# A change to a kernel

A Trainium2 kernel in Tile for eight cores. Each change is traced through the code before it is run; then its result is given, and at the end why.

## The inputs

From the reference program:

~~~python
D_MODEL = 1024
BATCH = 1
SEQ = 256
DEPTH = 2
GRID_W = 64
CTX_LEN = 256
N_MOD = 9
D_FF = 2816
NA_HEADS = 8
NA_HEAD_DIM = 64
NA_WIDTH = NA_HEADS * NA_HEAD_DIM
NA_KH = 8
NA_KW = 16
POOL_WINDOWS = (2, 4, 8, 16)
POOL_GROUPS = len(POOL_WINDOWS)
POOL_WIDTH = D_MODEL - NA_WIDTH
POOL_GROUP_DIM = POOL_WIDTH // POOL_GROUPS
EVEN_IN_WIDTH = 3 * NA_WIDTH + POOL_WIDTH
EVEN_MIX_WIDTH = NA_WIDTH + POOL_WIDTH
CONV_WIDTH = D_MODEL
CONV_K = 3
N_EVEN = (DEPTH + 1) // 2
N_ODD = DEPTH // 2
RMS_EPS = 1e-6
NEG_INF = -1e30
kernel_name = "hybrid_natten_pool_shortconv_dit"
_drawn_inputs = setup_float32
def setup_float32(seed: int = 0) -> dict:
    key = jax.random.key(0)
    ks = jax.random.split(key, 18)
    D = D_MODEL
    def nrm(k, shape, s):
        return jax.random.normal(k, shape, jnp.float32) * s
    return {
        "x": nrm(ks[0], (BATCH, SEQ, D), 1.0),
        "c": nrm(ks[1], (BATCH, D), 1.0),
        "ctx": nrm(ks[2], (BATCH, CTX_LEN, D), 1.0),
        "c_ctx": nrm(ks[3], (D,), 1.0),
        "mod_w": nrm(ks[4], (DEPTH, D, N_MOD * D), 0.5 * D ** -0.5),
        "mod_b": nrm(ks[5], (DEPTH, N_MOD * D), 0.01),
        "norm_g": 1.0 + nrm(ks[6], (DEPTH, 3, D), 0.02),
        "ffn_w13": nrm(ks[7], (DEPTH, 2, D, 2 * D_FF), D ** -0.5),
        "ffn_w2": nrm(ks[8], (DEPTH, 2, D_FF, D), D_FF ** -0.5),
        "even_w_in": nrm(ks[9], (N_EVEN, D, EVEN_IN_WIDTH), D ** -0.5),
        "even_w_out": nrm(ks[10], (N_EVEN, EVEN_MIX_WIDTH, D), EVEN_MIX_WIDTH ** -0.5),
        "na_rpb": nrm(ks[11], (N_EVEN, NA_HEADS, 2 * NA_KH - 1, 2 * NA_KW - 1), 0.1),
        "pool_w": nrm(ks[12], (N_EVEN, POOL_GROUPS, POOL_GROUP_DIM, POOL_GROUP_DIM), POOL_GROUP_DIM ** -0.5),
        "pool_scale": 1.0 + nrm(ks[13], (N_EVEN, POOL_WIDTH), 0.1),
        "conv_w_in": nrm(ks[14], (N_ODD, D, 3 * CONV_WIDTH), D ** -0.5),
        "conv_w": nrm(ks[15], (N_ODD, CONV_K, CONV_WIDTH), CONV_K ** -0.5),
        "conv_w_out": nrm(ks[16], (N_ODD, CONV_WIDTH, D), CONV_WIDTH ** -0.5),
        "final_g": 1.0 + nrm(ks[17], (D,), 0.02),
    }
def setup_float32(seed=0):
    import zlib
    import numpy as np
    out = dict(_drawn_inputs(seed))
    spreads = {}
    factors = {'mod_b': 3.06, 'norm_g': 3.816, 'na_rpb': 8.0, 'final_g': 2.892}
    for name, (base, spread) in spreads.items():
        noise = np.random.default_rng([zlib.crc32(name.encode()), seed]).standard_normal(out[name].shape)
        drawn = base * np.exp(spread * noise) if base else spread * noise
        out[name] = jnp.asarray(drawn.astype(out[name].dtype))
    for name, factor in factors.items():
        out[name] = (out[name] * factor).astype(out[name].dtype)
    return out
def setup_inputs():
    return {k: jnp.asarray(v).astype(jnp.bfloat16) for k, v in setup_float32(0).items()}
~~~

## The kernel

This version passes the check below.

~~~python
import numpy as np
import ml_dtypes
from concourse import bass, mybir
BF = mybir.dt.bfloat16
F32 = mybir.dt.float32
FP = mybir.dt.float16
I32 = mybir.dt.int32
ACT = mybir.ActivationFunctionType
ALU = mybir.AluOpType
AX = mybir.AxisListType
ALL = ("core_a", "core_b", "hbm")
EPS = 1e-6
NEG = -1e30
HID = 352
RA, RB, RC = -3.334410949664985, 4.997395048512424, 0.37551865
MW = [128, 128, 96]
def input_shard_spec():
    return {
        "ffn_w2": (None, None, ALL, None),
        "na_rpb": (None, ALL, None, None),
        "pool_w": (None, ("core_a", "core_b"), "hbm", None),
        "pool_scale": (None, ("core_a", "core_b")),
        "conv_w": (None, None, ALL),
        "conv_w_out": (None, ALL, None),
    }
def _consts():
    ident = np.eye(128, dtype=np.float32)
    anti = ident[::-1]
    sel = np.zeros((128, 16), np.float32)
    sel[np.arange(128), np.arange(128) % 16] = 1.0
    c = np.arange(64)
    start = np.clip(c - 8, 0, 48)
    ok = (c[None, :] >= start[:, None]) & (c[None, :] < start[:, None] + 16)
    m = np.where(ok, 0.0, NEG).astype(np.float32)
    mask = np.zeros((128, 4, 64), np.float32)
    for p in range(128):
        mask[p] = m[63 - (p % 64)][None]
    a = np.zeros((4, 256, 256), np.float32)
    t = np.arange(256)
    for g, w in enumerate((2, 4, 8, 16)):
        lo = np.clip(t - w // 2, 0, 256)
        hi = np.clip(t - w // 2 + w, 0, 256)
        for i in range(256):
            a[g, lo[i]:hi[i], i] = 1.0 / (hi[i] - lo[i])
            a[g, i, i] -= 1.0
    left = np.float64(np.float32(EPS))
    epsm = np.zeros((128, 128), np.float32)
    for p in range(4):
        epsm[p] = np.float32(ml_dtypes.bfloat16(left))
        left -= np.float64(epsm[p, 0])
    base = np.concatenate([ident, anti, sel, epsm, mask.reshape(128, 256)], axis=1)
    return base.astype(ml_dtypes.bfloat16), a.astype(ml_dtypes.bfloat16)
def kernel(tc, ins, outs):
    nc = tc.nc
    out = outs[0]
    V, S, G, T, Q = nc.vector, nc.scalar, nc.gpsimd, nc.tensor, nc.sync
    pid = Q.partition_id()
    base_np, pool_np = _consts()
    base_c = nc.inline_tensor(base_np, name="base_const")
    pool_c = nc.inline_tensor(pool_np, name="pool_const")
    scr = nc.dram_tensor("rpb_scratch", [7, 128], BF)
    with (
        tc.sbuf_pool(name="wp", bufs=1) as wp,
        tc.sbuf_pool(name="mwp", bufs=2) as mwp,
        tc.sbuf_pool(name="cm", bufs=1) as cm,
        tc.sbuf_pool(name="wk", bufs=2) as wk,
        tc.psum_pool(name="ps", bufs=1) as pp,
    ):
        rcv = [cm.tile([128, 1024], BF, name=f"rcv{i}") for i in range(8)]
        hnb = [cm.tile([128, 8, 8, 16], FP, name=f"hn{i}") for i in range(10)]
        mdr = [cm.tile([128, 24, 2], F32, name=f"mdr{i}") for i in range(6)]
        fin = [cm.tile([128, 1024], BF, name=f"fin{i}") for i in range(2)]
        shared = [t[:] for t in rcv + hnb + mdr + fin]
        groups = [list(range(8))]
        engines = {mybir.EngineType.PE, mybir.EngineType.DVE, mybir.EngineType.Activation,
                   mybir.EngineType.Pool, mybir.EngineType.SP}
        with tc.manual_schedule(engines=engines), tc.collective(replica_groups=groups, shared_outs=shared, sems=38) as cc:
            nsem = [0]
            def bcast(dst, src, **kw):
                sem = cc.sems[nsem[0]]
                nsem[0] += 1
                inc = cc.remote_dma_broadcast_einops(dst, src, remote_sem=sem, **kw)
                cc.wait_inc(sem, inc, acquire=[dst])
            def psum(tag, shape, dt=F32):
                return pp.tile(shape, dt, name="ps_" + tag, tag=tag)
            base = cm.tile([128, 656], BF, name="base")
            rowsA = wk.tile([16, 128], BF, name="rowsA", bufs=1)
            S.dma_start(out=base[:], in_=base_c[:])
            Q.dma_start(out=rowsA[0:8, :], in_=ins["c"][0].rearrange("(k p) -> k p", p=128))
            Q.dma_start(out=rowsA[8:16, :], in_=ins["c_ctx"][:].rearrange("(k p) -> k p", p=128))
            ident, anti, sel = base[:, 0:128], base[:, 128:256], base[:, 256:272]
            epsm, maskc = base[:, 272:400], base[:, 400:656]
            mwt = {}
            def load_mw(l, g):
                t = mwp.tile([128, 8, 384], BF, name="mw", tag="mw")
                v = ins["mod_w"][l].rearrange("(k p) n -> p k n", p=128)
                mwt[l, g] = t
                return [Q.dma_start(out=t[:], in_=v[:, :, bass.ds(pid * 384 + 3072 * g, 384)])]
            def after(inst, *loads):
                for load in loads:
                    for d in load():
                        tc.add_manual_dep(
                            d.ins, inst.ins.name,
                            mybir.DependencyInfo(mybir.DependencyClass.Sync, mybir.DependencyReason.DATA),
                            reason="load window")
            load_mw(0, 0)
            xin = wk.tile([64, 1024], BF, name="xin", bufs=1)
            for c4 in range(4):
                src = ins["x"] if c4 < 2 else ins["ctx"]
                Q.dma_start(out=xin[16 * c4:16 * c4 + 16, :],
                            in_=src[0, bass.ds(pid * 16 + 128 * (c4 % 2), 16), :])
            rowsB = wk.tile([128, 128], BF, name="rowsB", bufs=1)
            S.dma_start(out=rowsB[0:72, :], in_=ins["mod_b"][0].rearrange("(k p) -> k p", p=128))
            S.dma_start(out=rowsB[72:120, :], in_=ins["norm_g"].rearrange("l g (k p) -> (l g k) p", p=128))
            S.dma_start(out=rowsB[120:128, :], in_=ins["final_g"][:].rearrange("(k p) -> k p", p=128))
            rowsC = wk.tile([76, 128], BF, name="rowsC", bufs=1)
            S.dma_start(out=rowsC[0:72, :], in_=ins["mod_b"][1].rearrange("(k p) -> k p", p=128))
            S.dma_start(out=rowsC[72:75, :], in_=ins["conv_w"][0])
            S.dma_start(out=rowsC[75:76, :], in_=ins["pool_scale"][:, :])
            rrow = wk.tile([7, 128], BF, name="rrow", bufs=1)
            V.memset(rrow[:], 0.0)
            S.dma_start(out=rrow[:, 48:79], in_=ins["na_rpb"][0, 0, 4:11, :])
            S.dma_start(out=scr[:, :], in_=rrow[:])
            braw = wk.tile([128, 2, 4, 64], BF, name="braw", bufs=1)
            for i in range(2):
                for r2 in range(2):
                    S.dma_start(out=braw[64 * r2:64 * r2 + 64, i],
                                in_=bass.AP(scr, (2 - 2 * i + r2) * 128, [[1, 64], [128, 4], [1, 64]]))
            w13t, w2t = {}, {}
            def load_ffn(l, i):
                t = wp.tile([128, 8, 2 * HID], BF, name=f"w13_{l}{i}")
                v = ins["ffn_w13"][l, i].rearrange("(k p) n -> p k n", p=128)
                u = wp.tile([128, 3, 1024], BF, name=f"w2_{l}{i}")
                w = ins["ffn_w2"][l, i]
                w13t[l, i], w2t[l, i] = t, u
                return (
                    lambda: [Q.dma_start(out=t[:, :, 0:HID], in_=v[:, :, bass.ds(pid * HID, HID)])],
                    lambda: [Q.dma_start(out=t[:, :, HID:2 * HID], in_=v[:, :, bass.ds(pid * HID + 2816, HID)])],
                    lambda: [Q.dma_start(out=u[:, 0:2, :], in_=w[0:256].rearrange("(j p) n -> p j n", p=128)),
                             Q.dma_start(out=u[0:96, 2, :], in_=w[256:352])],
                )
            ldf = {(l, i): load_ffn(l, i) for l in range(2) for i in range(2)}
            ev = ins["even_w_in"][0].rearrange("(k p) n -> p k n", p=128)
            wkq = wp.tile([128, 8, 128], BF, name="wkq")
            wvu = wp.tile([128, 8, 128], BF, name="wvu")
            wcomb = wp.tile([128, 1024], BF, name="wcomb")
            wop = wp.tile([128, 1024], BF, name="wop")
            pq = Q.snap(pid // 2)
            pmat = wp.tile([128, 2, 256], BF, name="pmat")
            pw = wp.tile([64, 128], BF, name="pw")
            def load_kq():
                return [Q.dma_start(out=wkq[:, :, 0:64], in_=ev[:, :, bass.ds(pid * 64 + 512, 64)]),
                        Q.dma_start(out=wkq[:, :, 64:128], in_=ev[:, :, bass.ds(pid * 64, 64)])]
            def load_vu():
                return [Q.dma_start(out=wvu[:, :, 0:64], in_=ev[:, :, bass.ds(pid * 64 + 1024, 64)]),
                        Q.dma_start(out=wvu[:, :, 64:128], in_=ev[:, :, bass.ds(pid * 64 + 1536, 64)])]
            def load_eout():
                return [
                    Q.dma_start(out=pw[:], in_=ins["pool_w"][0, 0]),
                    Q.dma_start(out=wop[:], in_=ins["even_w_out"][0, bass.ds(pq * 128 + 512, 128), :]),
                    Q.dma_start(out=wcomb[0:64, :], in_=ins["even_w_out"][0, bass.ds(pid * 64, 64), :]),
                    Q.dma_start(out=pmat[:],
                                in_=pool_c[bass.ds(pq, 1), :, :].rearrange("o (j p) n -> p (o j) n", p=128)),
                ]
            wcv = wp.tile([128, 8, 3, 128], BF, name="wcv")
            cv = ins["conv_w_in"][0].rearrange("(k p) n -> p k n", p=128)
            wco = wp.tile([128, 1024], BF, name="wco")
            def load_cv(j):
                return lambda: [Q.dma_start(out=wcv[:, :, j, :], in_=cv[:, :, bass.ds(pid * 128 + 1024 * j, 128)])]
            def load_wco():
                return [Q.dma_start(out=wco[:], in_=ins["conv_w_out"][0])]
            ones = cm.tile([128, 128], BF, name="ones")
            V.memset(ones[:], 1.0 / 1024.0)
            one1 = cm.tile([128, 64], BF, name="one1")
            V.memset(one1[:], 1.0)
            pA = psum("m", [128, 16], BF)
            T.transpose(pA[:], rowsA[:], ident[0:16, 0:16])
            scf = cm.tile([128, 8, 2], F32, name="scf")
            S.activation(scf[:].rearrange("p k s -> p s k"), pA[:].rearrange("p (s k) -> p s k", s=2), ACT.Silu)
            sc = cm.tile([128, 8, 2, 2], BF, name="sc")
            V.tensor_copy(sc[:, :, 0, :], scf[:])
            V.tensor_tensor(sc[:, :, 1, :], scf[:], sc[:, :, 0, :], ALU.subtract)
            md = {}
            def mods(l, g):
                t = mwt[l, g]
                pm = psum("m", [128, 3, 2, 2])
                for j in range(3):
                    for k in range(8):
                        T.matmul(pm[:, j], lhsT=t[:, k, j * 128:(j + 1) * 128], rhs=sc[:, k],
                                 start=k == 0, stop=k == 7)
                pay = wk.tile([128, 3, 2], F32, name="mpay", tag="mpay")
                r = V.tensor_reduce(pay[:], pm[:].rearrange("p j h s -> p j s h"), AX.X, ALU.add)
                i = l * 3 + g
                bcast(mdr[i][:], pay[:], repeat="R p j s -> S p (R j) s")
                return r
            def mods_in(l, g):
                i = l * 3 + g
                m = cm.tile([128, 24, 2], F32, name=f"md{i}")
                bsrc = (colB if l == 0 else colC)[:, 24 * g:24 * g + 24]
                V.tensor_tensor(m[:], mdr[i][:], bsrc.unsqueeze(2).to_broadcast([128, 24, 2]), ALU.add)
                n = 2 if (l == 0 and g < 2) else 1
                gs = cm.tile([128, 2, 8], F32, name=f"gs{i}")
                for s in range(n):
                    V.scalar_tensor_tensor(gs[:, s, :], m[:, 8:16, s], 1.0, gcol(l, g), ALU.add, ALU.mult)
                gt = cm.tile([128, 2, 8], F32, name=f"gt{i}")
                for s in range(n):
                    V.tensor_scalar(gt[:, s, :], m[:, 16:24, s], 1.0 if g == 1 else 0.5, None, ALU.mult)
                md[l, g] = (gs, m, gt)
            def bk(ap):
                return ap.unsqueeze(2).to_broadcast([128, 8, 16])
            def rstd(v, n):
                y = wk.tile([128, n], F32, name="ny", tag=f"ny{n}")
                V.tensor_scalar(y[:].bitcast(I32), v.bitcast(I32), -0.5, 1597463007.0, ALU.mult, ALU.add)
                a = wk.tile([128, n], F32, name="na", tag=f"na{n}")
                V.tensor_tensor(a[:], y[:], y[:], ALU.mult)
                h = wk.tile([128, n], F32, name="nb", tag=f"nb{n}")
                V.tensor_tensor(h[:], a[:], v, ALU.mult)
                q = wk.tile([128, n], F32, name="nq", tag=f"nq{n}")
                V.scalar_tensor_tensor(q[:], h[:], RA, h[:], ALU.add, ALU.mult)
                r = wk.tile([128, n], F32, name="nr", tag=f"nr{n}")
                V.scalar_tensor_tensor(r[:], q[:], RB, y[:], ALU.add, ALU.mult)
                return r
            nh = [0]
            nr = [0]
            def a2a(ysb):
                i = nr[0] % 8
                nr[0] += 1
                bcast(rcv[i][:], ysb, rearrange="R (S t) d -> S (R t) d")
                return rcv[i]
            class Chain:
                def __init__(self, rc, x_old, gate, name):
                    self.rc, self.x_old, self.gate, self.name = rc, x_old, gate, name
                def res(self, gcols):
                    ps = psum("s", [128, 8, 16])
                    for k in range(8):
                        T.matmul(ps[:, k, :], lhsT=self.rc[:, k * 128:(k + 1) * 128], rhs=sel, start=True, stop=True)
                    t1 = wk.tile([128, 8, 16], F32, name="t1", tag="t1")
                    V.tensor_tensor(t1[:], ps[:], bk(self.gate), ALU.mult)
                    xn = cm.tile([128, 8, 16], F32, name=self.name)
                    V.tensor_tensor(xn[:], t1[:], self.x_old, ALU.add)
                    sq = wk.tile([128, 8, 16], BF, name="sq", tag="sq")
                    S.activation(sq[:], xn[:], ACT.Square)
                    xg = wk.tile([128, 8, 16], F32, name="xg", tag="xg")
                    V.tensor_tensor(xg[:], xn[:], bk(gcols), ALU.mult)
                    self.x, self.sq, self.xg = xn, sq, xg
                def rnorm(self):
                    st = psum("st", [128, 16])
                    T.matmul(st[:], lhsT=epsm, rhs=one1[:, 0:16], start=True, stop=False)
                    for k in range(8):
                        T.matmul(st[:], lhsT=ones[:], rhs=self.sq[:, k, :], start=False, stop=k == 7)
                    return rstd(st[:], 16)
                def norm(self, shift):
                    r = self.rnorm()
                    xr = wk.tile([128, 8, 16], F32, name="xr", tag="xr")
                    V.tensor_tensor(xr[:], self.xg[:], r[:].unsqueeze(1).to_broadcast([128, 8, 16]), ALU.mult)
                    self.z = wk.tile([128, 8, 16], FP, name="z", tag="z", bufs=4)
                    return V.tensor_tensor(self.z[:], xr[:], bk(shift), ALU.add)
                def send(self):
                    return send_hn(self.z[:])
            def send_hn(z):
                i = nh[0] % 10
                nh[0] += 1
                bcast(hnb[i][:], z, repeat="R p k t -> S p R k t")
                return hnb[i]
            def evict_y(y0, y1):
                ysb = wk.tile([128, 1024], BF, name="ysb", tag="ysb", bufs=3)
                S.copy(ysb[:, 0:512], y0[:])
                e = V.tensor_copy(ysb[:, 512:1024], y1[:])
                return e, a2a(ysb[:])
            def ffn(hn, l, i, fill):
                w13, w2 = w13t[l, i], w2t[l, i]
                def at(n):
                    for f in fill.get(n, ()):
                        f()
                hs = []
                for m in range(3):
                    mp = MW[m]
                    ps = psum(f"ab{m}", [128, 2, 128])
                    for ab in range(2):
                        for k in range(8):
                            T.matmul(ps[0:mp, ab, :], lhsT=w13[:, k, ab * HID + m * 128:ab * HID + m * 128 + mp],
                                     rhs=hn[:, :, k, :], start=k == 0, stop=k == 7)
                        if ab == 0:
                            sa = wk.tile([128, 128], F32, name="sa", tag=f"sa{m}")
                            self_i = S.activation(sa[0:mp, :], ps[0:mp, 0, :], ACT.Silu)
                            if m == 0 and "early" in fill:
                                after(self_i, *fill["early"])
                            at(2 * m)
                    h = wk.tile([128, 128], BF, name="h", tag=f"h{m}")
                    V.tensor_tensor(h[0:mp, :], sa[0:mp, :], ps[0:mp, 1, :], ALU.mult)
                    hs.append(h)
                    at(2 * m + 1)
                ysb = wk.tile([128, 1024], BF, name="ysb", tag="ysb", bufs=3)
                for n in range(2):
                    y = psum(f"y{n}", [128, 512])
                    for m in range(3):
                        mp = MW[m]
                        T.matmul(y[:], lhsT=hs[m][0:mp, :], rhs=w2[0:mp, m, n * 512:(n + 1) * 512],
                                 start=m == 0, stop=m == 2)
                    e = S.copy(ysb[:, n * 512:(n + 1) * 512], y[:])
                    if n == 0:
                        at(6)
                if "evict" in fill:
                    after(e, *fill["evict"])
                return a2a(ysb[:])
            pX = psum("y0", [128, 8, 64], BF)
            for k in range(8):
                T.transpose(pX[:, k, :], xin[:, k * 128:(k + 1) * 128], ident[0:64, 0:64])
            xr4 = cm.tile([128, 4, 8, 16], F32, name="xr4")
            V.tensor_copy(xr4[:].rearrange("p c k t -> p k c t"), pX[:].rearrange("p k (c t) -> p k c t", c=4))
            sq4 = wk.tile([128, 4, 8, 16], BF, name="sq4", bufs=1)
            S.activation(sq4[:], xr4[:], ACT.Square)
            ldf[0, 0][0]()
            mi = mods(0, 0)
            after(mi, ldf[0, 0][1])
            st4 = psum("st", [128, 64])
            T.matmul(st4[:], lhsT=epsm, rhs=one1[:], start=True, stop=False)
            for k in range(8):
                T.matmul(st4[:], lhsT=ones[:], rhs=sq4[:, :, k, :], start=False, stop=k == 7)
            pB = psum("y1", [128, 128], BF)
            T.transpose(pB[:], rowsB[:], ident)
            colB = cm.tile([128, 128], F32, name="colB")
            V.tensor_copy(colB[:, 0:72], pB[:, 0:72])
            V.tensor_scalar(colB[:, 72:128], pB[:, 72:128], RC, None, ALU.mult)
            gcol = lambda l, i: colB[:, 72 + (l * 3 + i) * 8:72 + (l * 3 + i) * 8 + 8]
            fg = colB[:, 120:128]
            r4 = rstd(st4[:], 64)
            xn4 = wk.tile([128, 4, 8, 16], F32, name="xn4", bufs=1)
            V.tensor_tensor(xn4[:], xr4[:],
                            r4[:].rearrange("p (c t) -> p c t", c=4).unsqueeze(2).to_broadcast([128, 4, 8, 16]),
                            ALU.mult)
            hn0 = [None] * 4
            mods_in(0, 0)
            gs, m, _ = md[0, 0]
            for c4 in (2, 3, 0, 1):
                s = c4 // 2
                xg = wk.tile([128, 8, 16], F32, name="xg", tag="xg")
                V.tensor_tensor(xg[:], xn4[:, c4], bk(gs[:, s, :]), ALU.mult)
                z = wk.tile([128, 8, 16], FP, name="z", tag="z", bufs=4)
                zi = V.tensor_tensor(z[:], xg[:], bk(m[:, 0:8, s]), ALU.add)
                if c4 == 2:
                    after(zi, ldf[0, 0][2])
                hn0[c4] = send_hn(z[:])
            xres = [xr4[:, c4] for c4 in range(4)]
            pC = psum("y1", [128, 76], BF)
            T.transpose(pC[:], rowsC[:], ident[0:76, 0:76])
            colC = cm.tile([128, 76], F32, name="colC")
            V.tensor_copy(colC[:], pC[:])
            bias = cm.tile([128, 2, 512], BF, name="bias")
            V.memset(bias[:, :, 256:512], 0.0)
            for i in range(2):
                V.tensor_tensor(bias[:, i, 0:256], braw[:, i].rearrange("p a b -> p (a b)"), maskc, ALU.add)
            ch = [None] * 4
            hn1 = [None] * 4
            def R(c, lg):
                return lambda: ch[c].res(md[lg][0][:, c // 2, :])
            def N(c, lg, *loads):
                return lambda: after(ch[c].norm(md[lg][1][:, 0:8, c // 2]), *loads)
            def start_chain(c, rc, lg, tag):
                ch[c] = Chain(rc, xres[c], md[lg][2][:, c // 2, :], f"{tag}_{c}")
            def fold():
                pP = psum("m", [128, 64], BF)
                T.transpose(pP[:], pw[:], ident[0:64, 0:64])
                pwT = wk.tile([128, 64], BF, name="pwT", bufs=1)
                V.tensor_scalar(pwT[:], pP[:], colC[:, 75:76], None, ALU.mult)
                for n in range(2):
                    pW = psum("m", [128, 512])
                    T.matmul(pW[64:128, :], lhsT=pwT[:], rhs=wop[:, n * 512:(n + 1) * 512], start=True, stop=True)
                    S.copy(wcomb[64:128, n * 512:(n + 1) * 512], pW[64:128, :])
            lm = lambda l, g: (lambda: load_mw(l, g))
            L1 = (0, 1)
            rc = ffn(hn0[2], 0, 0, {"early": [lm(0, 1)], "evict": [load_kq, load_vu]})
            start_chain(2, rc, (0, 0), "x1")
            mods(0, 1)
            rc = ffn(hn0[3], 0, 0, {1: [lambda: mods_in(0, 1)], 5: [R(2, L1)], 6: [N(2, L1)], "evict": [load_eout]})
            start_chain(3, rc, (0, 0), "x1")
            hn1[2] = ch[2].send()
            rc = ffn(hn0[0], 0, 0, {5: [R(3, L1)], 6: [N(3, L1)], "evict": [lm(0, 2), ldf[0, 1][0]]})
            start_chain(0, rc, (0, 0), "x1")
            hn1[3] = ch[3].send()
            rc = ffn(hn0[1], 0, 0, {1: [fold], 5: [R(0, L1)], 6: [N(0, L1, ldf[0, 1][1])]})
            start_chain(1, rc, (0, 0), "x1")
            hn1[0] = ch[0].send()
            S.preload_act_table(ACT.Exp)
            kc = cm.tile([64, 4, 128], FP, name="kc")
            vc = cm.tile([128, 4, 64], FP, name="vc")
            qc = cm.tile([64, 2, 128], FP, name="qc")
            uc = cm.tile([128, 2, 64], FP, name="uc")
            order4 = (2, 3, 0, 1)
            def proj_kq(c, tag):
                ps = psum(tag, [64, 2, 128])
                for j in range(2 if c < 2 else 1):
                    for k in range(8):
                        T.matmul(ps[:, j, :], lhsT=wkq[:, k, 64 * j:64 * j + 64], rhs=hn1[c][:, :, k, :],
                                 start=k == 0, stop=k == 7)
                S.copy(kc[:, c, :], ps[:, 0, :])
                if c < 2:
                    V.tensor_scalar(qc[:, c, :], ps[:, 1, :], 0.125, None, ALU.mult)
            identh = cm.tile([128, 128], FP, name="identh")
            V.tensor_copy(identh[:], ident)
            vut = {}
            def proj_vu(c, tag):
                ps = psum(tag, [128, 128])
                n = 128 if c < 2 else 64
                for k in range(8):
                    T.matmul(ps[0:n, :], lhsT=wvu[:, k, 0:n], rhs=hn1[c][:, :, k, :], start=k == 0, stop=k == 7)
                vut[c] = wk.tile([128, 128], FP, name="vut", tag="vut")
                V.tensor_copy(vut[c][0:n], ps[0:n])
            def trans_vu(c, tag):
                n = 128 if c < 2 else 64
                pv = psum(tag, [128, 128], FP)
                T.transpose(pv[:, 0:n], vut[c][0:n], identh[0:n, 0:n])
                V.tensor_copy(vc[:, c, :], pv[:, 0:64])
                if c < 2:
                    V.tensor_copy(uc[:, c, :], pv[:, 64:128])
            proj_kq(2, "ab0")
            proj_vu(2, "ab1")
            proj_kq(3, "ab0")
            proj_vu(3, "ab1")
            trans_vu(2, "ab2")
            trans_vu(3, "ab2")
            R(1, L1)()
            mods(0, 2)
            N(1, L1, ldf[0, 1][2])()
            hn1[1] = ch[1].send()
            proj_kq(0, "ab0")
            proj_vu(0, "ab1")
            trans_vu(0, "ab2")
            mods_in(0, 2)
            sps = [psum(f"y{i}", [128, 512]) for i in range(2)]
            for i in range(2):
                T.matmul(sps[i][:], lhsT=anti, rhs=bias[:, i, :], start=True, stop=False)
            T.matmul(sps[0][:, 256:512], lhsT=qc[:, 0, :], rhs=kc[:, 2:4].rearrange("p c t -> p (c t)"),
                     start=False, stop=False)
            T.matmul(sps[0][:, 0:128], lhsT=qc[:, 0, :], rhs=kc[:, 0, :], start=False, stop=False)
            proj_kq(1, "ab0")
            T.matmul(sps[0][:, 128:256], lhsT=qc[:, 0, :], rhs=kc[:, 1, :], start=False, stop=True)
            T.matmul(sps[1][:, 256:512], lhsT=qc[:, 1, :], rhs=kc[:, 2:4].rearrange("p c t -> p (c t)"),
                     start=False, stop=False)
            T.matmul(sps[1][:, 0:256], lhsT=qc[:, 1, :], rhs=kc[:, 0:2].rearrange("p c t -> p (c t)"),
                     start=False, stop=True)
            proj_vu(1, "ab1")
            trans_vu(1, "ab0")
            mix = cm.tile([128, 256], BF, name="mix")
            pd = psum("ab2", [128, 256])
            for j in range(2):
                T.matmul(pd[64:128, :], lhsT=uc[:, j, :], rhs=pmat[:, j, :], start=j == 0, stop=j == 1)
            pes, dgs = [], []
            for i in range(2):
                nm = wk.tile([128, 1], F32, name="nm", tag="nm")
                V.reduce_max(nm[:], sps[i][:], AX.X, negate=True)
                pe = wk.tile([128, 512], FP, name="pe", tag="pe")
                sm = wk.tile([128, 1], F32, name="sm", tag="sm")
                S.activation(pe[:], sps[i][:], ACT.Exp, bias=nm[:], scale=1.0, accum_out=sm[:])
                pes.append((pe, sm))
            V.tensor_copy(mix[64:128, :], pd[64:128, :])
            for i in range(2):
                pe, sm = pes[i]
                rs = wk.tile([128, 1], F32, name="rs", tag="rs")
                V.reciprocal(rs[:], sm[:])
                dg = wk.tile([128, 128], FP, name="dg", tag="dg")
                V.tensor_scalar(dg[:], ident, rs[:], None, ALU.mult)
                pt = psum(("m", "ab2")[i], [128, 4, 128])
                for j in range(4):
                    T.matmul(pt[:, j, :], lhsT=pe[:, j * 128:(j + 1) * 128], rhs=dg[:], start=True, stop=True)
                pts = wk.tile([128, 4, 128], FP, name="pts", tag="pts")
                V.tensor_copy(pts[:, 0:2], pt[:, 0:2])
                S.copy(pts[:, 2:4], pt[:, 2:4])
                po = psum(("st", "s")[i], [128, 128])
                for j in range(4):
                    T.matmul(po[0:64, :], lhsT=vc[:, j, :], rhs=pts[:, j, :], start=j == 0, stop=j == 3)
                V.tensor_copy(mix[0:64, i * 128:(i + 1) * 128], po[0:64, :])
                ys = []
                for n in range(2):
                    y = psum(f"ab{n}", [128, 512])
                    T.matmul(y[:], lhsT=mix[:, i * 128:(i + 1) * 128], rhs=wcomb[:, n * 512:(n + 1) * 512],
                             start=True, stop=True)
                    ys.append(y)
                xres[i] = ch[i].x[:]
                e, rc = evict_y(*ys)
                start_chain(i, rc, L1, "x2")
            S.preload_act_table(ACT.Silu)
            after(e, lm(1, 0))
            L = (0, 2)
            hn = [None, None]
            for c in range(2):
                R(c, L)()
                N(c, L)()
                hn[c] = ch[c].send()
            def ffn_stage(l, i, lg, nx, e0, z0, z1):
                for c in range(2):
                    xres[c] = ch[c].x[:]
                rc = ffn(hn[0], l, i, {"evict": e0, 1: [lambda: mods_in(*nx)]})
                start_chain(0, rc, lg, f"x{l}{i}")
                rc = ffn(hn[1], l, i, {5: [R(0, nx)], 6: [N(0, nx, *z0)]})
                start_chain(1, rc, lg, f"x{l}{i}")
                hn[0] = ch[0].send()
                R(1, nx)()
            mods(1, 0)
            ffn_stage(0, 1, (0, 2), (1, 0), ldf[1, 0][0:2], [lm(1, 1)], [])
            mods(1, 1)
            N(1, (1, 0), ldf[1, 0][2])()
            hn[1] = ch[1].send()
            ffn_stage(1, 0, (1, 0), (1, 1), [load_cv(1), load_cv(2), load_cv(0)], [lm(1, 2)], [])
            N(1, (1, 1), load_wco, ldf[1, 1][0])()
            hn[1] = ch[1].send()
            for c in range(2):
                xres[c] = ch[c].x[:]
            zp = cm.tile([128, 258], F32, name="zp")
            V.memset(zp[:, 0:1], 0.0)
            V.memset(zp[:, 257:258], 0.0)
            pj = [psum(f"ab{j}", [128, 2, 128]) for j in range(3)]
            cgs = cm.tile([128, 2, 128], F32, name="cgs")
            tap = lambda j: colC[:, 72 + j:73 + j]
            cb = [cm.tile([128, 128], F32, name=f"cb{c}") for c in range(2)]
            def conv_in(c, js):
                for j in js:
                    for k in range(8):
                        T.matmul(pj[j][:, c, :], lhsT=wcv[:, k, j, :], rhs=hn[c][:, :, k, :],
                                 start=k == 0, stop=k == 7)
            def conv_z(c):
                S.copy(cgs[:, c], pj[1][:, c])
                V.tensor_tensor(zp[:, 1 + 128 * c:129 + 128 * c], cgs[:, c], pj[2][:, c], ALU.mult)
            def conv_ab(c):
                a = wk.tile([128, 128], F32, name="ca", tag="ca")
                V.tensor_scalar(a[:], zp[:, 128 * c:128 * c + 128], tap(0), None, ALU.mult)
                V.scalar_tensor_tensor(cb[c][:], zp[:, 128 * c + 1:128 * c + 129], tap(1), a[:], ALU.mult, ALU.add)
            def conv_out(c):
                d = wk.tile([128, 128], F32, name="cd", tag="cd")
                V.scalar_tensor_tensor(d[:], zp[:, 128 * c + 2:128 * c + 130], tap(2), cb[c][:], ALU.mult, ALU.add)
                e = wk.tile([128, 128], BF, name="ce", tag="ce")
                V.tensor_tensor(e[:], d[:], pj[0][:, c], ALU.mult)
                ys = []
                for n in range(2):
                    y = psum(f"y{n}", [128, 512])
                    T.matmul(y[:], lhsT=e[:], rhs=wco[:, n * 512:(n + 1) * 512], start=True, stop=True)
                    ys.append(y)
                return evict_y(*ys)
            conv_in(0, (1, 2, 0))
            conv_z(0)
            conv_ab(0)
            mods(1, 2)
            conv_in(1, (1, 2))
            conv_z(1)
            conv_in(1, (0,))
            for c in range(2):
                e, rc = conv_out(c)
                start_chain(c, rc, (1, 1), "x5")
                if c == 0:
                    conv_ab(1)
            after(e, ldf[1, 1][1], ldf[1, 1][2])
            mods_in(1, 2)
            L = (1, 2)
            for c in range(2):
                R(c, L)()
                N(c, L)()
                hn[c] = ch[c].send()
            for c in range(2):
                xres[c] = ch[c].x[:]
            def final(c):
                r = ch[c].rnorm()
                z = wk.tile([128, 8, 16], BF, name="zo", tag="zo")
                V.tensor_tensor(z[:], ch[c].xg[:], r[:].unsqueeze(1).to_broadcast([128, 8, 16]), ALU.mult)
                pf = psum("m", [16, 8, 128], BF)
                for k in range(8):
                    T.transpose(pf[:, k, :], z[:, k, :], ident)
                pay = wk.tile([16, 1024], BF, name="fpay", tag="fpay")
                V.tensor_copy(pay[:], pf[:].rearrange("t k p -> t (k p)"))
                return pay
            def gather(c, pay):
                bcast(fin[c][:], pay[:], repeat="R t d -> S (R t) d")
                Q.dma_start(out=out[0, 128 * c:128 * c + 128, :], in_=fin[c][:])
            pays = [None, None]
            def final0():
                pays[0] = final(0)
            rc = ffn(hn[0], 1, 1, {})
            start_chain(0, rc, (1, 2), "x6")
            rc = ffn(hn[1], 1, 1, {5: [lambda: ch[0].res(fg)], 6: [final0]})
            start_chain(1, rc, (1, 2), "x6")
            gather(0, pays[0])
            ch[1].res(fg)
            gather(1, final(1))
~~~

## The check

Each version is built for the chip and then run in the instruction-level simulator with its race detector on. The run must end, and the outputs must be finite and agree with the reference within bounds. A version can fail by a data race, a semaphore race, a deadlock, NaN or inf, wrong values, a read of memory that it has not written, or a refusal by the build. The simulator fills memory that was never written with NaN and refuses most reads of bytes that still belong to an earlier tile. Tile gives a tile its slot at its first write; tiles of one tag take their slots in the order in which the code first writes them, while other ready work may be reordered; a deadlock over slots is found when the kernel is built. The race detector takes semaphore waits and drains, with what follows from them, as order. Queue order serves between TensorE's matmuls and transposes, except in the row-tile case below; on another engine it does not order a compute instruction's write after an earlier compute instruction's read, whatever the distance. It also counts as data races, when nothing orders them, two engines on one PSUM bank and 32-partition quadrant, reads included; two matmuls from different row tiles of one tiling mode into one bank and quadrant; and two Pool instructions in which different Q7 cores both read or both write the same 16 partitions, the cores being counted from each operand's start partition. A wait on an engine's compute instruction covers its earlier compute instructions. Most reads of SBUF or PSUM bytes last written under another tensor's name are refused, padding included.

## Change 1, to the kernel above

~~~diff
--- before.py
+++ after.py
@@ -83,11 +83,16 @@
                 cc.wait_inc(sem, inc, acquire=[dst])
             def psum(tag, shape, dt=F32):
                 return pp.tile(shape, dt, name="ps_" + tag, tag=tag)
+            S.preload_act_table(ACT.Silu)
             base = cm.tile([128, 656], BF, name="base")
+            S.dma_start(out=base[:], in_=base_c[:])
             rowsA = wk.tile([16, 128], BF, name="rowsA", bufs=1)
-            S.dma_start(out=base[:], in_=base_c[:])
             Q.dma_start(out=rowsA[0:8, :], in_=ins["c"][0].rearrange("(k p) -> k p", p=128))
             Q.dma_start(out=rowsA[8:16, :], in_=ins["c_ctx"][:].rearrange("(k p) -> k p", p=128))
+            xin = wk.tile([64, 1024], BF, name="xin", bufs=1)
+            for i, n in enumerate(("x", "ctx")):
+                Q.dma_start(out=xin[32 * i:32 * i + 32, :].rearrange("(c t) d -> c t d", c=2),
+                            in_=ins[n][0].rearrange("(c q) d -> c q d", c=2)[:, bass.ds(pid * 16, 16), :])
             ident, anti, sel = base[:, 0:128], base[:, 128:256], base[:, 256:272]
             epsm, maskc = base[:, 272:400], base[:, 400:656]
             mwt = {}
@@ -104,28 +109,10 @@
                             mybir.DependencyInfo(mybir.DependencyClass.Sync, mybir.DependencyReason.DATA),
                             reason="load window")
             load_mw(0, 0)
-            xin = wk.tile([64, 1024], BF, name="xin", bufs=1)
-            for c4 in range(4):
-                src = ins["x"] if c4 < 2 else ins["ctx"]
-                Q.dma_start(out=xin[16 * c4:16 * c4 + 16, :],
-                            in_=src[0, bass.ds(pid * 16 + 128 * (c4 % 2), 16), :])
             rowsB = wk.tile([128, 128], BF, name="rowsB", bufs=1)
             S.dma_start(out=rowsB[0:72, :], in_=ins["mod_b"][0].rearrange("(k p) -> k p", p=128))
             S.dma_start(out=rowsB[72:120, :], in_=ins["norm_g"].rearrange("l g (k p) -> (l g k) p", p=128))
             S.dma_start(out=rowsB[120:128, :], in_=ins["final_g"][:].rearrange("(k p) -> k p", p=128))
-            rowsC = wk.tile([76, 128], BF, name="rowsC", bufs=1)
-            S.dma_start(out=rowsC[0:72, :], in_=ins["mod_b"][1].rearrange("(k p) -> k p", p=128))
-            S.dma_start(out=rowsC[72:75, :], in_=ins["conv_w"][0])
-            S.dma_start(out=rowsC[75:76, :], in_=ins["pool_scale"][:, :])
-            rrow = wk.tile([7, 128], BF, name="rrow", bufs=1)
-            V.memset(rrow[:], 0.0)
-            S.dma_start(out=rrow[:, 48:79], in_=ins["na_rpb"][0, 0, 4:11, :])
-            S.dma_start(out=scr[:, :], in_=rrow[:])
-            braw = wk.tile([128, 2, 4, 64], BF, name="braw", bufs=1)
-            for i in range(2):
-                for r2 in range(2):
-                    S.dma_start(out=braw[64 * r2:64 * r2 + 64, i],
-                                in_=bass.AP(scr, (2 - 2 * i + r2) * 128, [[1, 64], [128, 4], [1, 64]]))
             w13t, w2t = {}, {}
             def load_ffn(l, i):
                 t = wp.tile([128, 8, 2 * HID], BF, name=f"w13_{l}{i}")
@@ -181,6 +168,10 @@
             V.tensor_copy(sc[:, :, 0, :], scf[:])
             V.tensor_tensor(sc[:, :, 1, :], scf[:], sc[:, :, 0, :], ALU.subtract)
             md = {}
+            def warm(n):
+                w = psum("w", [128, 512])
+                for _ in range(n):
+                    T.matmul(w[:], lhsT=ident, rhs=base[:, 0:512], start=True, stop=True)
             def mods(l, g):
                 t = mwt[l, g]
                 pm = psum("m", [128, 3, 2, 2])
@@ -231,11 +222,13 @@
                 def __init__(self, rc, x_old, gate, name):
                     self.rc, self.x_old, self.gate, self.name = rc, x_old, gate, name
                 def res(self, gcols):
-                    ps = psum("s", [128, 8, 16])
+                    ss = psum("s", [128, 256])
+                    ps, self.st = ss[:, 0:128].rearrange("p (k t) -> p k t", k=8), ss[:, 128:144]
                     for k in range(8):
                         T.matmul(ps[:, k, :], lhsT=self.rc[:, k * 128:(k + 1) * 128], rhs=sel, start=True, stop=True)
+                    T.matmul(self.st, lhsT=epsm, rhs=one1[:, 0:16], start=True, stop=False)
                     t1 = wk.tile([128, 8, 16], F32, name="t1", tag="t1")
-                    V.tensor_tensor(t1[:], ps[:], bk(self.gate), ALU.mult)
+                    V.tensor_tensor(t1[:], ps, bk(self.gate), ALU.mult)
                     xn = cm.tile([128, 8, 16], F32, name=self.name)
                     V.tensor_tensor(xn[:], t1[:], self.x_old, ALU.add)
                     sq = wk.tile([128, 8, 16], BF, name="sq", tag="sq")
@@ -244,11 +237,9 @@
                     V.tensor_tensor(xg[:], xn[:], bk(gcols), ALU.mult)
                     self.x, self.sq, self.xg = xn, sq, xg
                 def rnorm(self):
-                    st = psum("st", [128, 16])
-                    T.matmul(st[:], lhsT=epsm, rhs=one1[:, 0:16], start=True, stop=False)
                     for k in range(8):
-                        T.matmul(st[:], lhsT=ones[:], rhs=self.sq[:, k, :], start=False, stop=k == 7)
-                    return rstd(st[:], 16)
+                        T.matmul(self.st, lhsT=ones[:], rhs=self.sq[:, k, :], start=False, stop=k == 7)
+                    return rstd(self.st, 16)
                 def norm(self, shift):
                     r = self.rnorm()
                     xr = wk.tile([128, 8, 16], F32, name="xr", tag="xr")
@@ -281,11 +272,11 @@
                             T.matmul(ps[0:mp, ab, :], lhsT=w13[:, k, ab * HID + m * 128:ab * HID + m * 128 + mp],
                                      rhs=hn[:, :, k, :], start=k == 0, stop=k == 7)
                         if ab == 0:
-                            sa = wk.tile([128, 128], F32, name="sa", tag=f"sa{m}")
-                            self_i = S.activation(sa[0:mp, :], ps[0:mp, 0, :], ACT.Silu)
-                            if m == 0 and "early" in fill:
-                                after(self_i, *fill["early"])
                             at(2 * m)
+                    sa = wk.tile([128, 128], F32, name="sa", tag=f"sa{m}")
+                    si = S.activation(sa[0:mp, :], ps[0:mp, 0, :], ACT.Silu)
+                    if m == 0 and "early" in fill:
+                        after(si, *fill["early"])
                     h = wk.tile([128, 128], BF, name="h", tag=f"h{m}")
                     V.tensor_tensor(h[0:mp, :], sa[0:mp, :], ps[0:mp, 1, :], ALU.mult)
                     hs.append(h)
@@ -310,10 +301,23 @@
             V.tensor_copy(xr4[:].rearrange("p c k t -> p k c t"), pX[:].rearrange("p k (c t) -> p k c t", c=4))
             sq4 = wk.tile([128, 4, 8, 16], BF, name="sq4", bufs=1)
             S.activation(sq4[:], xr4[:], ACT.Square)
+            rowsC = wk.tile([76, 128], BF, name="rowsC", bufs=1)
+            S.dma_start(out=rowsC[0:72, :], in_=ins["mod_b"][1].rearrange("(k p) -> k p", p=128))
+            S.dma_start(out=rowsC[72:75, :], in_=ins["conv_w"][0])
+            S.dma_start(out=rowsC[75:76, :], in_=ins["pool_scale"][:, :])
+            rrow = wk.tile([7, 128], BF, name="rrow", bufs=1)
+            V.memset(rrow[:], 0.0)
+            S.dma_start(out=rrow[:, 48:79], in_=ins["na_rpb"][0, 0, 4:11, :])
+            S.dma_start(out=scr[:, :], in_=rrow[:])
             ldf[0, 0][0]()
             mi = mods(0, 0)
             after(mi, ldf[0, 0][1])
-            st4 = psum("st", [128, 64])
+            braw = wk.tile([128, 2, 4, 64], BF, name="braw", bufs=1)
+            for i in range(2):
+                for r2 in range(2):
+                    Q.dma_start(out=braw[64 * r2:64 * r2 + 64, i],
+                                in_=bass.AP(scr, (2 - 2 * i + r2) * 128, [[1, 64], [128, 4], [1, 64]]))
+            st4 = psum("s", [128, 64])
             T.matmul(st4[:], lhsT=epsm, rhs=one1[:], start=True, stop=False)
             for k in range(8):
                 T.matmul(st4[:], lhsT=ones[:], rhs=sq4[:, :, k, :], start=False, stop=k == 7)
@@ -466,7 +470,7 @@
                 pts = wk.tile([128, 4, 128], FP, name="pts", tag="pts")
                 V.tensor_copy(pts[:, 0:2], pt[:, 0:2])
                 S.copy(pts[:, 2:4], pt[:, 2:4])
-                po = psum(("st", "s")[i], [128, 128])
+                po = psum(("s", "w")[i], [128, 128])
                 for j in range(4):
                     T.matmul(po[0:64, :], lhsT=vc[:, j, :], rhs=pts[:, j, :], start=j == 0, stop=j == 3)
                 V.tensor_copy(mix[0:64, i * 128:(i + 1) * 128], po[0:64, :])
~~~

### Trace

1. Hunks in order.
 - Preamble: `S.preload_act_table(ACT.Silu)` is added, the `base` load moves ahead of the `rowsA` tile, and four `xin` loads become two with a split partition axis.
 - The old `xin`, `rowsC`, `rrow`, `scr` and `braw` block is removed from its place.
 - `warm(n)` is defined with PSUM tag `w`.
 - `res`: the tile of tag `s` grows to [128, 256] F32. Columns 0:128 hold `ps` and 128:144 hold `self.st`, and the epsm matmul moves in here.
 - `rnorm`: loses tag `st` and its opening matmul.
 - `ffn`: the Silu moves behind both halves of the matmuls.
 - `rowsC`, `rrow` and `scr` return after `sq4`; `braw` returns on the Q queue; `st4` takes tag `s`.
 - `po` uses tags `s` and `w`.

2. The `xin` source is `ins[n][0].rearrange("(c q) d -> c q d", c=2)[:, bass.ds(pid * 16, 16), :]`.
 With 256 rows, q is 128, so c=0 reads rows pid*16..+15 and c=1 reads 128+pid*16..+15. For i=0 the destination is partitions 0..31, with c=0 in 0..15 and c=1 in 16..31. For i=1 it is 32..63.
 The old loop gave c4=0,1 from x at 0..15 and 16..31, and c4=2,3 from ctx at 32..47 and 48..63. The placement is identical, and 2*16*1024 elements stand on both sides.

3. Is the destination legal? `xin[32 * i:32 * i + 32, :].rearrange("(c t) d -> c t d", c=2)` has steps of 16 rows (count 2), 1 row (count 16) and 1 element (count 1024).
 The Trainium skill's DMA page warns that a non-leading dim stepping whole partitions builds and runs, but lands in the wrong bytes on the chip, since the partition comes from dim 0 only.
 Taken literally, t would walk inside partitions 0 and 16, and partitions 1..15 would stay unwritten. T.transpose of `xin` would then read NaN.
 Against that, c and t are an order-preserving split. 16 rows times 2 and 1 row times 16 name exactly the single run of 32 rows, unlike the page's permuted `(k p) f -> p k f`. Flat indexing gives the intended rows. Whether the pattern is folded before emission is not printed, so this place stays the main risk.

4. Tags of PSUM. Before: m, y0, y1, ab0, ab1, ab2, s, st, which is eight. After: `st` has no user left and `w` is used by `po`, so the set is m, y0, y1, ab0, ab1, ab2, s, w, again eight at one bank each. `ss` is 256*4 = 1024 bytes and fits a bank. `warm` is never called, so its matmul on `base[:, 0:512]` never runs.

5. Written-bits in bank `s`. In `res`, for k=0, 4 and 7 the matmul writes columns 0:16, 64:80 and 112:128 with start and stop both True. Each start clears the bank's bits but not its data.
 Then `T.matmul(self.st, lhsT=epsm, rhs=one1[:, 0:16], start=True, stop=False)` clears again and sets bits on columns 128..143. `rnorm` runs k=0..7 with start=False on those columns, so all eight add onto the eps seed. Could a start fall between? Only another `s` tile would do that, which step 6 examines. `ps` is never accumulated afterwards, so its cleared bits harm nothing.

6. Slot order on `s`, with one buffer.
 - `st4` comes first; its last reader is in `rstd(st4[:], 64)`, before the first ffn.
 - Next come R(2), N(2) at points 5 and 6 of the second ffn, then R(3), N(3), then R(0), N(0), then R(1), `mods(0, 2)`, N(1). `mods` uses `m`.
 - `po` for i=0 follows N(1), and the copy into `mix` frees it. After that loop R(0), N(0), R(1), N(1) run.
 - In `ffn_stage`, R(0) and N(0) are fills 5 and 6, R(1) follows, and N(1) comes after the stage.
 - In the last stage, `ch[0].res(fg)`, final0, `ch[1].res(fg)` and final(1) run in turn.
 No second `s` tile is first written while an earlier `self.st` still needs a read. There is no slot cycle.

7. Is there a bank conflict between T's seed and V's read of `ps`? The seed is written in code before `V.tensor_tensor(t1[:], ps, bk(self.gate), ALU.mult)`. Both views belong to `ss`, and same-bank accesses by two engines within one tensor are serialized, so V waits for the seed.
 The following T write into the bank takes `rhs=self.sq[:, k, :]`, which comes from `xn`, which comes from `t1`; it cannot start until V's read has ended. The read of columns 0:128 happens while the other group is open, but those columns are not in that group: their matmuls have start and stop both True.

8. `rstd(self.st, 16)` bitcasts a 16-column F32 view to I32. The start is 128*4 = 512 bytes, a multiple of four. Each V instruction has one PSUM input: `V.tensor_tensor(h[:], a[:], v, ALU.mult)` takes `a` from SBUF.

9. In ffn, m=0 now runs ab=0, at(0), ab=1, at(0), then Silu, then the product. Fill keys are 1, 5 and 6, so the even points 0, 2 and 4 are empty and 5 comes after `h` for m=2. (Correction: at(2*m) runs only under ab == 0, so once.) `sa` is written before `h` reads it, and V's read of the bank follows S through `sa`. The early load now waits on `si`, a later instruction; `mw` has two buffers and `mods(0, 1)` comes after the ffn, so nothing circles.

10. `scr` is written by an S DMA and read by Q DMAs. Queue order did not order the reads of `scr` after its write even on one queue, so the order must come from tracking of `scr` itself; the writer still precedes the readers in code. The S chain needs `V.memset(rrow[:], 0.0)`, which follows V's copy of `xr4`, which needs `xin` and `base`, both loaded early.
 Q holds `ldf[0, 0][1]` for `mi`, which needs `mw` and `sc`, also loaded earlier on Q. `braw` is then issued with no cycle, and `bias` reads it later. `rowsC` is loaded before `T.transpose(pC[:], rowsC[:], ...)`.

11. `po` for i=1 in `w` writes partitions 0:64 and `mix` reads 0:64. The preloaded Silu table touches no data.

12. Forecast. The arithmetic, the banks, the slots and the queue order hold in every place followed. The riskiest new access is the partition-split `xin` destination; the closing fact is that `"(c t) d -> c t d"` keeps row order, so its bytes are the plain 32-row block. If partitions are taken strictly from dim 0, the first failure would be NaN that the transposes carry out of unwritten `xin` rows, or a refusal of the pattern. A pass is expected, with considerable doubt on that line.

Verdict before the run: it passes the check (chance of passing: 57 in 100).

### Result

The version read memory that it had not written, or went out of bounds.

~~~text
concourse.bass_interp.WorkerFailure: Worker process crashed during simulation: 1 (exit code 1), 2 (exit code 1), 3 (exit code 1), 4 (exit code 1), 5 (exit code 1), 6 (exit code 1), 7 (exit code 1), 8 (exit code 1)
Worker 1 raised ValueError: xin_148: access pattern [[16384, 2], [1, 16384]] at element offset 0, with 2-byte elements, spans bytes [0, 32768) of each partition, counted from the tensor's first byte there, but the tensor's bytes there are [0, 2048). On trn2 a run past the end does not wrap into the next partition: it lands on whatever is allocated after the tensor in the same one. Keep the access inside the tensor, or allocate one tensor that covers the whole range
(The other workers' errors are in this exception's `raised`, and on stderr.)
~~~

## Trying a fix

Step 3 found this fault. The `(c t) d -> c t d` view of `xin` leaves dim 0 with 2 partitions; t and d fold into `[1, 16384]`, so 32768 bytes are asked of a 2048-byte row. Each load needs its 16 partitions in dim 0.

~~~diff
--- before.py
+++ after.py
@@ -92,6 +92,7 @@
             xin = wk.tile([64, 1024], BF, name="xin", bufs=1)
             for i, n in enumerate(("x", "ctx")):
-                Q.dma_start(out=xin[32 * i:32 * i + 32, :].rearrange("(c t) d -> c t d", c=2),
-                            in_=ins[n][0].rearrange("(c q) d -> c q d", c=2)[:, bass.ds(pid * 16, 16), :])
+                for c in range(2):
+                    Q.dma_start(out=xin[32 * i + 16 * c:32 * i + 16 * c + 16, :],
+                                in_=ins[n][0, bass.ds(pid * 16 + 128 * c, 16), :])
             ident, anti, sel = base[:, 0:128], base[:, 128:256], base[:, 256:272]
             epsm, maskc = base[:, 272:400], base[:, 400:656]
~~~

Each of four loads now names 16 partitions in dim 0 and 1024 elements per row, with the source rows and destinations of the passing kernel, still ahead of `load_mw(0, 0)`. No tile grows. The remaining risk is a second fault that the crash hid: the shared bank of `ss`, the `braw` loads on Q behind the `scr` write, or tag `w`. Their order and written-bits hold when followed through the code, so a pass is likely. Chance of passing: 88 in 100.

The patched version passed the check.

The run confirms that the access pattern was the only thing that failed this check, though the patched version was not run on a chip. The patch cures the fault and adds no waits. It keeps the earlier place of the `xin` loads and gives up one part of the change, the merging of four transfers into two. The pass covers the other hunks only together; none was tested alone.

## Why change 1 failed

The rule that decides the case is that an SBUF operand takes its partitions from dim 0 alone, and every later dim steps inside the partition's row; the Trainium skill's DMA page gives it for transfers. Before the change, each load wrote a plain slice `xin[16 * c4:16 * c4 + 16, :]`, whose dim 0 is the 16 partitions. By that page the fault is real on a chip too. This kernel was not run on a chip.

The trace in hindsight. Step 3 reached the place and computed the right steps. It then set the rule aside with "c and t are an order-preserving split" and "Flat indexing gives the intended rows", and left the outcome to an unprinted fold. Flat indexing is the very reading that the rule denies, and merging can join t with d, which are contiguous.

Step 3's claim that the pattern names "exactly the single run of 32 rows" is false for that reason. Step 2's "with c=0 in 0..15 and c=1 in 16..31" and "The placement is identical" rest on the same flat reading and are false for the destination. Step 12 named this line as the riskiest and still forecast a pass; its "its bytes are the plain 32-row block" is false for the same reason.

Step 10's "also loaded earlier on Q" is false for `sc`, which is not loaded but computed from `rowsA`, through a transpose that uses `ident` out of `base`, which `S` loads. No cycle follows from that.

Step 6's R(2), N(2) at points 5 and 6 of the second ffn match the fills, and step 4's eight tags recount correctly. The pass of the patched version agrees with both.

To carry over. When a rearrange splits the partition axis of an SBUF tile, as in merging several DMAs into row blocks, check that dim 0 alone still covers every partition and that the later dims stay within one row's bytes. This holds for a source as for a destination, and for the operands of compute engines too.
